# A change to a kernel

A Trainium2 kernel in raw Bass. Each change is traced through the code before it is run; then its result is given, and at the end why.

## The inputs

From the reference program:

~~~python
D_MODEL = 1024
BATCH = 1
SEQ = 256
DEPTH = 2
HEAD_DIM = 64
N_HEADS = D_MODEL // HEAD_DIM
N_MIXERS = 4
GROUP_HEADS = N_HEADS // N_MIXERS
GROUP_WIDTH = GROUP_HEADS * HEAD_DIM
D_FF = 4 * D_MODEL
NORM_EPS = 1e-6
Q_BLOCK = 128
NEG_INF = -1e30
FORCE = 1e30
TINY = 1e-30
N_BUCKETS = 32
MAX_DISTANCE = 128
N_BIAS_HEADS = 3 * GROUP_HEADS
MOBA_BLOCK = 256
MOBA_TOPK = 3
MOBA_Q_CHUNK = 64
NSA_KV_DIM = HEAD_DIM
CMP_LEN = 32
CMP_STRIDE = 16
CMP_HIDDEN = 256
SLC_LEN = 64
SLC_TOPN = 4
WINDOW = 512
DIFF_HALF = HEAD_DIM // 2
SPLIT_SIZES = ((GROUP_WIDTH,) * 3
               + (GROUP_WIDTH,) * 3
               + (GROUP_WIDTH,)
               + (NSA_KV_DIM,) * 6
               + (3 * GROUP_HEADS,)
               + (GROUP_WIDTH,) * 3)
D_IN = sum(SPLIT_SIZES)
GRID_W = 64
CTX_LEN = 256
N_MIXERS_2 = 3
CHUNK = 64
EPS = 1e-6
ALPHA = (2 * DEPTH) ** 0.25
BETA = (8 * DEPTH) ** -0.25
M_INNER = 2 * D_MODEL
M_HEADS = 4
M_DV = M_INNER // M_HEADS
M_DQK = M_DV // 2
def setup_inputs(seed=0):
    out = dict(first_inputs(seed))
    for name, value in second_inputs(seed + 1).items():
        if name != "x":
            out[name + "_2"] = value
    return out
def setup_inputs(seed=0):
    import zlib
    import numpy as np
    out = dict(_drawn_inputs(seed))
    spreads = {}
    factors = {'cmp_pos_k': 8.0,
     'cmp_pos_v': 3.117,
     'diff_lambda': 3.555,
     'ada_b_2': 5.054,
     'ffn_conv_b_2': 8.0,
     'm_conv_b_2': 8.0,
     'm_w_gates_2': 3.162,
     'm_norm_g_2': 8.0,
     'a_w_dq_2': 8.0,
     'a_q_norm_2': 8.0,
     'a_w_uq_2': 8.0,
     'a_w_dkv_2': 3.552,
     'a_kv_norm_2': 8.0,
     'a_w_out_2': 3.721}
    for name, (base, spread) in spreads.items():
        noise = np.random.default_rng([zlib.crc32(name.encode()), seed]).standard_normal(out[name].shape)
        drawn = base * np.exp(spread * noise) if base else spread * noise
        out[name] = jnp.asarray(drawn.astype(out[name].dtype))
    for name, factor in factors.items():
        out[name] = (out[name] * factor).astype(out[name].dtype)
    return out
~~~

## The kernel

This version passes the check below. Parts that the changes do not touch are left out, as marked.

~~~python
import math
from contextlib import ExitStack
import numpy as np
import concourse.bass as bass
from concourse import mybir
P = 128
F32 = mybir.dt.float32
ALU = mybir.AluOpType
ACT = mybir.ActivationFunctionType
AX = mybir.AxisListType.X
D = 1024
KD = D // P
T = 256
T2 = 2 * T
LAT = T
DEPTH = 2
EPS = 1e-6
# ... lines 18 to 20 left out
SLOT = 2048
R = 2
BANKS = 8
# ... lines 24 to 28 left out
ALPHA = (2 * DEPTH) ** 0.25
# ... lines 30 to 32 left out
MK = 16
# ... lines 34 to 39 left out
        self.at, self.n = {}, 0
    def add(self, name, count=1):
        self.at[name] = self.n
        self.n += count
    def __call__(self, name, i=0):
        return self.at[name] + i
def units():
# ... lines 47 to 57 left out
    for h in range(4):
        for c in range(2):
            out.append(dict(kind="df", h=h, q=10 + h // 2, k=12 + h // 2, r=64 * (h % 2) + 32 * c, kk=32, v=("vn", 2),
                            bias=8 + h, first=c == 0, last=c == 1, chunk=6 + h // 2, row=64 * (h % 2), c=c))
# ... lines 62 to 64 left out
FR = mybir.dt.float32r
# ... lines 66 to 98 left out
def consts_layout():
    p = Plan()
    p.add("ident", 128)
    p.add("ones", 128)
    p.add("rope", 256)
# ... lines 104 to 109 stand in the diff
CON = consts_layout()
class Group:
    def __init__(self, name, tickets, K, T_, src, natural=False, fresh=None):
        self.fresh = fresh
        self.name, self.tickets, self.K, self.T, self.src, self.natural = name, tickets, K, T_, src, natural
        across = tickets // (T_ // P) * 4 if natural else tickets
        self.kc = next(c for c in (8, 4, 2) if c * across <= SLOT // P)
# ... lines 117 to 128 left out
        g.w0, g.s0, g.q0 = self.n, len(self.split), self.q
# ... lines 130 to 177 left out
def ticket_plan():
# ... lines 179 to 215 left out
    for h in range(MH):
# ... lines 217 to 220 left out
        n.add(("m_den", h))
        n.add(("m_rec", h), 2)
# ... lines 223 to 233 stand in the diff
    n.add("a_dq", 3)
    n.add("a_kvn")
# ... lines 236 to 240 left out
    for i in range(2 * AH + 4):
        if i < 2 * AH:
            n.add(("aS", i))
        if 0 <= i - 2 < 2 * AH:
            n.add(("aPT", i - 2))
# ... lines 246 to 256 stand in the diff
    return n
ST = stream_plan()
N = ticket_plan()
def W(name, i=0):
    return ST.w[name] + i
def G(*name):
    return ST.g[name if len(name) > 1 else name[0]]
# ... lines 264 to 266 left out
    def __call__(self, sem, more=1):
        self.n[id(sem)] = self.n.get(id(sem), 0) + more
        return self.n[id(sem)]
def build(nc, tokens, stream, side, params, params1, consts, onehot, out, scratch):
    with ExitStack() as ctx:
        def sb(name, shape):
            return ctx.enter_context(nc.sbuf_tensor(name, shape, F32))
        def sem(name):
            return ctx.enter_context(nc.semaphore(name))
        bank = [ctx.enter_context(nc.psum_tensor(f"bank{i}", [P, 512], F32)) for i in range(BANKS)]
        ring = sb("ring", [P, R, SLOT])
        ws = ctx.enter_context(nc.sbuf_tensor("ws", [P, 2, 2, SLOT], FR))
# ... lines 279 to 282 left out
        slot_done = sem("slot_done")
        x_high = sem("input_high_ready")
        x_done = sem("input_split")
        chunk_done = sem("chunk_multiplied")
        bank_full = [sem(f"bank_full{i}") for i in range(BANKS)]
        bank_free = [sem(f"bank_free{i}") for i in range(BANKS)]
        xT = sb("xT", [P, KD, T2])
        hT = sb("hT", [P, KD, T2])
        par = sb("par", [P, PAR.n])
        con = sb("con", [P, CON.n])
        eps = sb("eps", [P, 1])
        one = sb("one", [P, 1])
        stat = sb("stat", [P, 2, T2])
        A1 = MIXER
        arena = sb("arena", [P, A1])
        def region(off, shape):
            n = int(np.prod(shape))
            ap = arena[:, off:off + n]
            if len(shape) == 2:
                ap = ap.rearrange("p (a b) -> p a b", a=shape[0])
            if len(shape) == 3:
                ap = ap.rearrange("p (a b c) -> p a b c", a=shape[0], b=shape[1])
            return ap
        def par_at(name, i=0, n=1):
            return par[:, PAR(name, i):PAR(name, i) + n]
# ... lines 308 to 310 left out
        ones = con_at("ones", 128)
# ... lines 312 to 325 left out
        bias = region(o("bias"), (12, 384))
# ... lines 327 to 347 left out
        halves = par1_at("halves", 0, 128)
# ... lines 349 to 354 stand in the diff
            o.add(name, n)
# ... lines 356 to 358 left out
        xc = region(o("xc"), (MK, T2))
# ... lines 360 to 363 left out
        grow = region(o("P"), (6, T2))
# ... lines 365 to 370 stand in the diff
        ffa = region(o("xc") + KD * T2, (NFF, T2))
        o = Plan()
        for name, n in (("ckv", 2 * T2), ("cq", 3 * T), ("kr", T2), ("rt", 2 * T), ("kn", AH * T2), ("v", 4 * D), ("qn", AH * T),
                        ("qr", AH * T), ("oT", AH * T), ("ap", 3 * T2), ("apt", 2 * 4 * T), ("ast", 16 * 4),
# ... lines 375 to 390 left out
        osb = region(o("osb"), (2, D))
# ... lines 392 to 403 left out
        ln_ready = sem("layer_norm_ready")
# ... lines 405 to 413 left out
        dve_own, act_own = sem("dve_own"), sem("act_own")
        small_ready = sem("small_constants_ready")
        cbias_ready = sem("compressed_bias_ready")
        sq_ready = sem("squares_ready")
        rstd_ready = sem("rstd_ready")
# ... lines 419 to 424 stand in the diff
        exp_ready = sem("exp_ready")
# ... lines 426 to 436 left out
        out_copied = sem("out_copied")
        def ps(n, lo=0, hi=512):
            return bank[n % BANKS][:, lo:hi]
# ... lines 440 to 446 left out
        def split_x(q, i):
            return xs[:, i, ST.chunks[q][3] * T:ST.chunks[q][3] * T + ST.chunks[q][0].T]
# ... lines 449 to 458 left out
        def _(sp):
# ... lines 460 to 473 left out
            sp.dma_start(tz, bass.AP(tensor=hnd, offset=4 * 512, ap=[[1, P], [512, 4], [1, 353]])).then_inc(dma_bias, 16)
            def load(w):
                sp.wait_ge(slot_done, w - R + 1)
                sp.dma_start(ring[:, w % R, :], stream[w]).then_inc(slot_full[w % R], 16)
            def load_span(first, end):
                with sp.Fori(0, (end - first) // R) as turn:
                    for i in range(R):
                        sp.wait_ge(slot_done, turn * R + (first + i - R + 1))
# ... lines 482 to 485 left out
            def load_side(l, j):
                n = N(("rms1", l)) if j < SIDE else N(("hid", l)) if j < SIDE + CMP_W else N(("ada", l, j - SIDE - CMP_W))
                sp.wait_ge(bank_full[n % BANKS], n // BANKS + 1)
                sp.dma_start(side_slots[:, side_at(j), :], side[SIDE_W * l + j]).then_inc(side_full[side_at(j)], 16)
            at = R
            for l in range(DEPTH):
# ... lines 492 to 497 left out
                at = ST.w[("out", l)] + R
                for w in range(first + 2 * CMP_W, at):
                    load(w)
# ... lines 501 to 509 stand in the diff
            mm = nc.tensor.matmul
            def slot(w, kc):
                n = SLOT // kc
                return ring[:, w % R, 0:kc * n].rearrange("p (k n) -> p k n", k=kc)
# ... lines 514 to 516 left out
            def linear(g, first=0, end=None):
                N0 = N(g.name)
                for k in range(first, g.K if end is None else end):
                    w, j, q = g.w0 + k // g.kc, k % g.kc, g.q0 + k
                    if j == 0:
                        pe.wait_ge(slot_done, w + 1)
                    pe.wait_ge(x_done, q + 1)
                    cols = SLOT // g.kc
                    a = [ws[:, (g.s0 + k // g.kc) % 2, i, j * cols:(j + 1) * cols] for i in range(2)]
                    x = [split_x(q, i) for i in range(2)]
                    for p in range(g.tickets):
                        n = N0 + p
                        if k == 0:
                            if n >= BANKS:
                                pe.wait_ge(bank_free[n % BANKS], n // BANKS)
                        for i, (wi, xi) in enumerate(((0, 0), (0, 1), (1, 0))):
                            first, last = k == i == 0, k == g.K - 1 and i == 2
                            if not g.natural:
                                ins = mm(ps(n, 0, g.T), a[wi][:, p * P:(p + 1) * P], x[xi], start=first, stop=last)
                            else:
                                nh = g.tickets // (g.T // P)
                                width = 396 if nh == 2 and g.T == T and p % 2 else 512
                                ins = mm(ps(n, 0, width), x[xi][:, (p // nh) * P:(p // nh + 1) * P],
                                         a[wi][:, (p % nh) * 512:(p % nh) * 512 + width], start=first, stop=last)
                        if k == g.K - 1:
# ... lines 542 to 547 stand in the diff
                for _ in range(count):
                    mm(ps(n, at, at + cols), ones, con[:, 0:cols], start=True, stop=True)
            def sum_squares(n, src, chunks, cols, stationary, by_chunk=False):
                if not by_chunk:
                    pe.wait_ge(sq_ready, seen(sq_ready))
                if n >= BANKS:
                    pe.wait_ge(bank_free[n % BANKS], n // BANKS)
                for k in range(chunks):
                    if by_chunk:
                        pe.wait_ge(sq_ready, seen(sq_ready))
                    ins = mm(ps(n, 0, cols), stationary, src(k), start=(k == 0), stop=(k == chunks - 1))
                ins.then_inc(bank_full[n % BANKS], 1)
# ... lines 560 to 566 left out
            mm(bank[n % BANKS][0:12, :], par1[0:33, PAR1("table"):PAR1("table") + 12], oh, start=True, stop=True).then_inc(bank_full[n % BANKS], 1)
# ... lines 568 to 728 left out
            for h in range(MH):
# ... lines 730 to 762 left out
                for z in range(2):
# ... lines 764 to 767 left out
                    mm(ps(n), ident[0:64, r:r + 1].to_broadcast([64, P]), rows[0:64, 2, :], start=True, stop=True).then_inc(bank_full[n % BANKS], 1)
                linear(G("m_og", h), 5)
                pe.wait_ge(W_ready, seen(W_ready))
                for e in range(4):
# ... lines 772 to 774 left out
                    for st_ in range(4):
                        ins = mm(ps(n, T_AT[st_], T2), mv[:, st_, h * T2 + e * P:h * T2 + (e + 1) * P],
                                 mP[:, 0, OFF[st_]:OFF[st_] + T2 - T_AT[st_]], start=(st_ == 0), stop=(st_ == 3))
                    ins.then_inc(bank_full[n % BANKS], 1)
# ... lines 779 to 803 stand in the diff
            keep_warm(N("a_qn"), T, T, 4)
            sum_squares(N("a_qn"), lambda k: cks[:, k, 0:T], 3, T, ones)
            keep_warm(N("a_ukv"), T, T, 6)
            linear(G("a_ukv"))
# ... lines 808 to 810 left out
            pe.wait_ge(bank_free[N("a_dkv", 2) % BANKS], N("a_dkv", 2) // BANKS + 1)
# ... lines 812 to 814 left out
            for i in range(2 * AH + 4):
                if i < 2 * AH:
# ... lines 817 to 824 left out
                    mm(ps(n), qr[0:64, h, t * P:(t + 1) * P], krope[0:64, :], start=False, stop=True).then_inc(bank_full[n % BANKS], 1)
# ... lines 826 to 834 left out
                if i >= 4 and i % 2 == 0 and (i - 4) // 2 < AH:
# ... lines 836 to 840 left out
                    pe.wait_ge(bank_free[N(("aPT", 2 * h + 1)) % BANKS], N(("aPT", 2 * h + 1)) // BANKS + 1)
# ... lines 842 to 863 stand in the diff
            own = Count()
# ... lines 865 to 871 left out
            def weights_to(s_):
                while fed["w"] <= s_:
# ... lines 874 to 878 left out
                    for half in range(2):
                        c = slice(half * SLOT // 2, (half + 1) * SLOT // 2)
                        do(ws[:, i % 2, 0, c], ring[:, w % R, c], ACT.Copy).then_inc(w_high, 1)
                    fed["w"] += 1
            def feed_to(q_):
                while fed["q"] <= q_:
                    q = fed["q"]
                    g, k, _, _, before = ST.chunks[q]
                    s_ = g.s0 + k // g.kc
                    weights_to(s_)
                    if g.src == "ffa":
                        act_.wait_ge(ffa_ready, NFF * g.name[1] + k + 1)
                    elif g.fresh is not None:
                        act_.wait_ge(h_ready, KD * g.fresh + k + 1)
                    if before is not None:
                        act_.wait_ge(*chunk_end(before))
                    do(split_x(q, 0), source(g, k), ACT.Copy).then_inc(x_high, 1)
                    fed["q"] += 1
                    if (k % g.kc == 1 or k == g.K - 1) and follows(s_):
                        weights_to(s_ + 1)
# ... lines 899 to 907 left out
            def rstd(n, cols, count):
                act_.wait_ge(bank_full[n % BANKS], n // BANKS + 1)
                do(stat[:, 1, 0:cols], ps(n, 0, cols), ACT.Ln, bias=eps[:, :], scale=1.0 / count).then_inc(bank_free[n % BANKS], 1)
                act_.wait_ge(bank_free[n % BANKS], n // BANKS + 1)
                do(stat[:, 0, 0:cols], stat[:, 1, 0:cols], ACT.Exp, scale=-0.5).then_inc(rstd_ready, 1)
# ... lines 913 to 916 left out
                do(xT[:, k, :], ps(N("xT", k)), ACT.Copy).then_inc(bank_free[N("xT", k) % BANKS], 1)
            act_.wait_ge(bank_free[N("xT", KD - 1) % BANKS], N("xT", KD - 1) // BANKS + 1)
            for l in range(DEPTH):
# ... lines 920 to 925 left out
                for i in range(2):
                    g = G("proj", l, i)
                    feed(g, 1)
                    for p in range(g.tickets):
                        n = N(g.name) + p
                        act_.wait_ge(bank_full[n % BANKS], n // BANKS + 1)
                        piece = 8 * i + p
# ... lines 933 to 961 left out
                for i in range(NU + 3):
# ... lines 963 to 993 left out
                    if 0 <= i - 2 < NU:
# ... lines 995 to 999 left out
                        else:
                            do(ptb[:, j % 2, :], ps(n, 0, 384), ACT.Copy).then_inc(bank_free[n % BANKS], 1)
                    if 0 <= i - 3 < NU and UNITS[i - 3]["last"]:
                        u, n = UNITS[i - 3], N(("O", l, i - 3))
                        act_.wait_ge(bank_full[n % BANKS], n // BANKS + 1)
                        half = slice(u["row"], u["row"] + 64)
                        do(mixed[half, u["chunk"], :], bank[n % BANKS][half, 0:T], ACT.Copy).then_inc(bank_free[n % BANKS], 1)
# ... lines 1007 to 1024 left out
                feed(G("down", l))
            norm_squares(("down", DEPTH - 1))
# ... lines 1027 to 1032 stand in the diff
                return do(dst, ps(n, 0, cols), ACT.Identity, scale=w[:, 1:2], bias=b)
            for i in range(5):
                if i < 4:
                    nxt = G("m_up", i)
                for k in range(KD):
                    if i < 4:
                        feed_to(nxt.q0 + k)
                    if i and 1 <= k < 3:
                        for p in range(2 * k - 2, 2 * k):
# ... lines 1042 to 1047 left out
                            do(xm[:, j, :], ps(n), ACT.Copy).then_inc(bank_free[n % BANKS], 1)
                    if i and 2 <= k < 6:
                        j = 4 * (i - 1) + k - 2
                        act_.wait_ge(conv_ready, seen(conv_ready))
                        do(xc[:, j, :], mqk[:, j % 4, :], ACT.Silu).then_inc(silu_ready, 1)
# ... lines 1053 to 1056 left out
            do(grow[64:128, 1, :], grow[64:128, 0, :], ACT.Abs).then_inc(act_own, 1)
            act_.wait_ge(act_own, own(act_own))
            do(grow[64:128, 1, :], grow[64:128, 1, :], ACT.Exp, scale=-1.0).then_inc(act_own, 1)
# ... lines 1060 to 1064 left out
            for h in range(MH):
# ... lines 1066 to 1070 left out
                if h == 0:
                    n = N("m_aT")
                    act_.wait_ge(bank_full[n % BANKS], n // BANKS + 1)
                    do(aT.rearrange("p a b -> p (a b)"), ps(n, 0, 256), ACT.Copy).then_inc(bank_free[n % BANKS], 1)
            for h in range(MH):
# ... lines 1076 to 1086 left out
                for j in range(4):
                    n = N(("m_qk", h), j)
                    act_.wait_ge(bank_full[n % BANKS], n // BANKS + 1)
                    (do(mqk[:, j, :], ps(n), ACT.Copy, scale=1.0 if j < 2 else 1.0 / 16)).then_inc(bank_free[n % BANKS], 1)
# ... lines 1091 to 1097 left out
                do(mqk.rearrange("p a b -> p (a b)"), hs[:, 4 * h:4 * h + 4, :].rearrange("p a b -> p (a b)"), ACT.Square
                   ).then_inc(sq_ready, 1)
# ... lines 1100 to 1110 stand in the diff
                    last = i == groups
                    nxt = G("ffn_out", l) if last else G("ffn_in", l, i)
                    before = G("ffn_in", l, i - 1).tickets // 2 if i else 0
                    start = int(l == 0 and not last)
                    for k in range(KD):
                        feed_to(nxt.q0 + k)
                        for p in range(before):
# ... lines 1118 to 1124 left out
                            centre_tap(ctmp[:, j % 4, lo:], n, T2 - lo, par_at(("fconv_w", l), 3 * j, 3),
                                       par_at(("fconv_b", l), j)).then_inc(centre_ready, 1)
                            do(graw[:, j % 4, lo:], ps(n, 0, T2 - lo), ACT.Copy).then_inc(bank_free[n % BANKS], 1)
                            n += 1
                            act_.wait_ge(bank_full[n % BANKS], n // BANKS + 1)
                            do(fup[:, j % 4, lo:], ps(n, 0, T2 - lo), ACT.Copy).then_inc(bank_free[n % BANKS], 1)
# ... lines 1131 to 1135 left out
                        if i == 1 and k >= 6:
                            scale_residual((5, 7)[l], lo, k - 6)
# ... lines 1138 to 1146 stand in the diff
                act_.wait_ge(bank_full[n % BANKS], n // BANKS + 1)
                do(ckv[:, j, :], ps(n), ACT.Copy).then_inc(bank_free[n % BANKS], 1)
            act_.wait_ge(bank_free[n % BANKS], n // BANKS + 1)
            do(cks[:, 0:2, :], ckv, ACT.Square).then_inc(sq_ready, 1)
            feed(G("a_dq"))
            for j in range(3):
                n = N("a_dq", j)
                act_.wait_ge(bank_full[n % BANKS], n // BANKS + 1)
                do(cq[:, j, :], ps(n, 0, T), ACT.Copy).then_inc(bank_free[n % BANKS], 1)
            act_.wait_ge(bank_free[n % BANKS], n // BANKS + 1)
            rstd(N("a_kvn"), T2, T2 // 2)
            do(cks[:, :, 0:T], cq, ACT.Square).then_inc(sq_ready, 1)
# ... lines 1159 to 1161 left out
            for h in range(AH):
                n = N("a_ukv", h)
                act_.wait_ge(bank_full[n % BANKS], n // BANKS + 1)
                do(kn[:, h, :], ps(n), ACT.Copy).then_inc(bank_free[n % BANKS], 1)
            act_.wait_ge(ckn_ready, 2)
            feed(G("a_v"), 1)
            for t in range(4):
                for c in range(2):
                    n = N("a_v", 2 * t + c)
                    act_.wait_ge(bank_full[n % BANKS], n // BANKS + 1)
                    do(av[:, t, c * T2:(c + 1) * T2], ps(n), ACT.Copy).then_inc(bank_free[n % BANKS], 1)
# ... lines 1173 to 1175 left out
            for h in range(AH):
                n = N(("a_uq", 0), h)
                act_.wait_ge(bank_full[n % BANKS], n // BANKS + 1)
                do(qn[:, h, :], ps(n, 0, T), ACT.Copy).then_inc(bank_free[n % BANKS], 1)
            feed(G("a_uq", 1))
            for i in range(2 * AH + 4):
# ... lines 1182 to 1186 left out
                if 0 <= i - 2 < 2 * AH:
# ... lines 1188 to 1190 left out
                    do(apt[:, (j // 2) % 2, :, (j % 2) * P:(j % 2 + 1) * P], ps(n).rearrange("p (a b) -> p a b", a=4),
                               ACT.Copy).then_inc(bank_free[n % BANKS], 1)
                if i >= 4 and i % 2 == 0 and (i - 4) // 2 < AH:
                    h = (i - 4) // 2
                    n = N(("aO", h))
                    act_.wait_ge(bank_full[n % BANKS], n // BANKS + 1)
# ... lines 1197 to 1211 stand in the diff
            own = Count()
            v = nc.vector
            stt = v.scalar_tensor_tensor
            fed = {"w": 0, "q": 0}
            def weights_to(s_):
                while fed["w"] <= s_:
                    i = fed["w"]
                    w = ST.split[i][0]
                    for half in range(2):
                        c = slice(half * SLOT // 2, (half + 1) * SLOT // 2)
                        dve.wait_ge(w_high, 2 * i + half + 1)
                        ins = v.tensor_tensor(ws[:, i % 2, 1, c], ring[:, w % R, c], ws[:, i % 2, 0, c].bitcast(F32), ALU.subtract)
                    ins.then_inc(slot_done, 1)
                    fed["w"] += 1
            def feed_to(q_):
                while fed["q"] <= q_:
                    q = fed["q"]
                    g, k, _, _, before = ST.chunks[q]
                    s_ = g.s0 + k // g.kc
                    weights_to(s_)
                    if g.src == "ffa":
                        dve.wait_ge(ffa_ready, NFF * g.name[1] + k + 1)
                    elif g.fresh is not None:
                        dve.wait_ge(h_ready, KD * g.fresh + k + 1)
                    dve.wait_ge(x_high, q + 1)
                    v.tensor_tensor(split_x(q, 1), source(g, k), split_x(q, 0).bitcast(F32),
                                    ALU.subtract).then_inc(x_done, 1)
                    fed["q"] += 1
                    if (k % g.kc == 1 or k == g.K - 1) and follows(s_):
                        weights_to(s_ + 1)
# ... lines 1242 to 1258 left out
            for l in range(DEPTH):
# ... lines 1260 to 1326 left out
                for i in range(NU + 1):
# ... lines 1328 to 1346 left out
                    if i < NU:
                        n = N(("S", l, i))
                        scale = u["kk"] ** -0.5
# ... lines 1350 to 1360 left out
                            stt(s, ps(n, 0, 384), scale, bias[:, u["bias"], :], ALU.mult, ALU.add).then_inc(bank_free[n % BANKS], 1)
# ... lines 1362 to 1437 left out
            def modulate(l, part, k, segs=(0, 1)):
                for seg in segs:
                    t = slice(seg * T, seg * T + T)
                    ins = v.tensor_scalar(hT[:, k, t], xT[:, k, t], mod_at(l, part + 1, k, seg), mod_at(l, part, k, seg),
                                          ALU.mult, ALU.add)
                ins.then_inc(h_ready, 1)
# ... lines 1444 to 1514 left out
            for h in range(MH):
# ... lines 1516 to 1560 left out
                stt(rows[0:64, 2, :], dn, -1.0, rows[0:64, 1, :], ALU.mult, ALU.max).then_inc(dve_own, 1)
# ... lines 1562 to 1578 left out
                for e in range(4):
                    n = N(("m_PV", h), e)
                    dve.wait_ge(bank_full[n % BANKS], n // BANKS + 1)
                    dve.wait_ge(bank_free[N(("m_og", h), e) % BANKS], N(("m_og", h), e) // BANKS + 1)
# ... lines 1583 to 1591 stand in the diff
                    for seg in segs:
                        t = slice(seg * T, seg * T + T)
                        ins = stt(xT[:, g, t], ps(n, (seg - segs[0]) * T, (seg - segs[0] + 1) * T), mod_at(l, part, g, seg),
# ... lines 1595 to 1619 stand in the diff
                for i in range(groups + 1):
                    last = i == groups
                    nxt = G("ffn_out", l) if last else G("ffn_in", l, i)
                    before = G("ffn_in", l, i - 1).tickets // 2 if i else 0
                    for k in range(KD):
# ... lines 1625 to 1631 left out
                        if 3 <= k < 3 + before:
                            j = per * (i - 1) + k - 3
                            n = N(G("ffn_in", l, i - 1).name) + 2 * (k - 3) + 1
                            dve.wait_ge(act_silu, seen(act_silu))
# ... lines 1636 to 1646 stand in the diff
            rope = con_at("rope", 256)
            def rotate(dst, n, lo):
                v.tensor_tensor(rt[0:64, 0, :], bank[n % BANKS][0:64, lo:lo + T], rope[0:64, :], ALU.mult)
                v.tensor_tensor(rt[0:64, 1, :], bank[n % BANKS][64:128, lo:lo + T], rope[64:128, :], ALU.mult).then_inc(dve_own, 1)
# ... lines 1651 to 1656 left out
            dve.wait_ge(rstd_ready, seen(rstd_ready))
# ... lines 1658 to 1661 left out
            dve.wait_ge(rstd_ready, seen(rstd_ready))
# ... lines 1663 to 1670 left out
            for i in range(2 * AH + 1):
# ... lines 1672 to 1676 left out
                if i < 2 * AH:
# ... lines 1678 to 1681 left out
                    v.tensor_scalar(ast[:, i, 1:2], ast[:, i, 0:1], A_SCALE, None, ALU.mult).then_inc(amax_ready, 1)
                if i:
                    j = i - 1
                    dve.wait_ge(bank_free[N(("aS", j)) % BANKS], N(("aS", j)) // BANKS + 1)
# ... lines 1686 to 1696 stand in the diff
    def put(name, a):
        c[:, CON(name):CON(name) + a.shape[1]] = a
    put("ident", np.eye(P))
    put("ones", np.ones((P, P)))
# ... lines 1701 to 1705 left out
    put("tri", np.concatenate([np.where(keys >= p, 0.0, -NEG), np.where(keys <= p, 0.0, -NEG)], 1))
    pick = np.zeros((P, 127))
# ... lines 1708 to 1713 stand in the diff
    cos = [np.cos(a) for a in ang for _ in range(2)]
    sin = [sign * np.sin(a) for a in ang for sign in (-1, 1)]
    put("rope", np.concatenate(cos + sin, 0))
# ... lines 1717 to 1722 left out
def cols(v):
    return np.asarray(v).reshape(-1, P).T
def pack_params1(x, strict, cmask):
    a = np.zeros((P, PAR1.n), np.float32)
    def put(name, v):
        v = np.asarray(v)
        a[:v.shape[0], PAR1(name):PAR1(name) + v.shape[1]] = v
# ... lines 1730 to 1743 left out
def pack_params(x):
    a = np.zeros((P, PAR.n), np.float32)
    def put(name, v):
        v = np.asarray(v)
        a[:v.shape[0], PAR(name):PAR(name) + v.shape[1]] = v
    for l in range(DEPTH):
        put(("g_attn", l), cols(x["norm_attn"][l]))
        put(("g_mlp", l), cols(x["norm_mlp"][l]))
        put(("subln", l), np.tile(x["diff_subln"][l], 2)[:, None])
# ... lines 1753 to 1772 left out
def pack_stream(x):
    s = np.zeros((ST.n, P, SLOT), np.float32)
    side = np.zeros((DEPTH * SIDE_W, P, SLOT), np.float32)
    def put(w, a, kc=None, s=s):
        k = a.shape[0] // P
        full = np.zeros((kc or k, P, SLOT // (kc or k)), np.float32)
        full[:k, :, :a.shape[1]] = a.reshape(k, P, a.shape[1])
        s[w] = full.transpose(1, 0, 2).reshape(P, SLOT)
# ... lines 1781 to 1786 left out
    for l in range(DEPTH):
# ... lines 1788 to 1790 left out
        kc, vc, ks, vs, kw, vw = (c(1792 + 64 * i, 64) for i in range(6))
# ... lines 1792 to 1859 left out
~~~

## The check

Each version is built for the chip and then run in the instruction-level simulator with its race detector on. The run must end, and the outputs must be finite and agree with the reference within bounds. A version can fail by a data race, a semaphore race, a deadlock, NaN or inf, wrong values, a read of memory that it has not written, or a refusal by the build. The simulator fills memory that was never written with NaN and refuses most reads of bytes that still belong to an earlier tile.

## Change 1, to the kernel above

~~~diff
--- before.py
+++ after.py
@@ -104,6 +104,7 @@
     p.add("tri", 256)
     p.add("pick", 127)
     p.add("strips", 2)
+    p.add("sums", 2)
     return p
 PAR = params_layout()
 PAR1 = params1_layout()
@@ -223,11 +224,13 @@
         n.add(("m_PV", h), 4)
         n.add(("m_rms", h))
     n.add("m_out", 8)
+    n.add(("part", 0))
     n.add(("mean", 0))
     n.add(("var", 0))
     for i in range(NFF // 2):
         n.add(("ffn_in", 0, i), 4)
     n.add(("ffn_out", 0), 8)
+    n.add(("part", 1))
     n.add(("mean", 1))
     n.add(("var", 1))
     n.add("a_dkv", 3)
@@ -246,11 +249,13 @@
         if i >= 4 and i % 2 == 0 and (i - 4) // 2 < AH:
             n.add(("aO", (i - 4) // 2))
     n.add("a_out", 8)
+    n.add(("part", 2))
     n.add(("mean", 2))
     n.add(("var", 2))
     for i in range(6):
         n.add(("ffn_in", 1, i), 8 if i < 5 else 4)
     n.add(("ffn_out", 1), 8)
+    n.add(("part", 3))
     n.add(("mean", 3))
     n.add(("var", 3))
     n.add("oT", 4)
@@ -349,6 +354,7 @@
         mod = sb("mod", [P, DEPTH, 96])
         cs = sb("cs", [P, KD, 32])
         scrap = sb("scrap", [P, DEPTH])
+        fold = sb("fold", [P, 6, KD])
         o = Plan()
         for name, n in (("xm", MK * T2), ("xc", MK * T2), ("v", MK * T2), ("qk", 4 * T2), ("P", 6 * T2),
                         ("rows", 3 * T2), ("aT", 4 * 64)):
@@ -365,6 +371,7 @@
         rows = region(o("rows"), (3, T2))
         aT = region(o("aT"), (4, 64))
         sq2 = region(o("xc"), (KD, T2))
+        psum = region(o("xc") + KD * T2, (T2,))
         ctmp = region(o("xm"), (4, T2))
         graw = region(o("xm") + 4 * T2, (4, T2))
         fup = region(o("xm") + 8 * T2, (4, T2))
@@ -419,6 +426,10 @@
         h_ready = sem("h_ready")
         centred_ready = sem("centred_ready")
         scaled_ready = sem("residual_scaled")
+        msq_ready = sem("squared_mean_ready")
+        var_ready = sem("variance_ready")
+        z_ready = sem("normalized_ready")
+        fold_ready = sem("folded_scales_ready")
         x3_ready = sem("x3_ready")
         hid_ready = sem("hidden_ready")
         logits_ready = sem("logits_ready")
@@ -501,9 +512,11 @@
                 for j in range(CMP_W, SIDE_W):
                     load_side(l, j)
             load_span(at, ST.n)
-            sp.wait_ge(out_copied, 1)
-            sp.dma_start(out.rearrange("b (a p) d -> p (b a) d", p=P), osb).then_inc(dma_out, 16)
-            sp.wait_ge(dma_out, 16)
+            for c in range(2):
+                f = slice(c * T2, c * T2 + T2)
+                sp.wait_ge(out_copied, c + 1)
+                sp.dma_start(out.rearrange("b (a p) d -> p (b a) d", p=P)[:, :, f], osb[:, :, f]).then_inc(dma_out, 16)
+            sp.wait_ge(dma_out, 32)
         @block.tensor
         def _(pe):
             seen = Count()
@@ -542,6 +555,53 @@
                             ins.then_inc(bank_full[n % BANKS], 1)
                         elif p == g.tickets - 1:
                             ins.then_inc(chunk_done, 1)
+            def summed_tail(g, i, lo):
+                N0, k0 = N(g.name), g.K - 2
+                w, cols = g.w0 + k0 // g.kc, SLOT // g.kc
+                n_part = N(("part", i))
+                def piece(p, k):
+                    a = [ws[:, (g.s0 + k // g.kc) % 2, j, (k % g.kc) * cols + p * P:(k % g.kc) * cols + p * P + P] for j in range(2)]
+                    x = [split_x(g.q0 + k, j) for j in range(2)]
+                    mm(ps(N0 + p, 0, g.T), a[0], x[0], start=False, stop=False)
+                    mm(ps(N0 + p, 0, g.T), a[0], x[1], start=False, stop=False)
+                    return mm(ps(N0 + p, 0, g.T), a[1], x[0], start=False, stop=k == g.K - 1)
+                def sums(p):
+                    pe.wait_ge(sq_ready, seen(sq_ready, 2))
+                    if p == 0:
+                        pe.wait_ge(bank_free[n_part % BANKS], n_part // BANKS)
+                    for c in range(4):
+                        src = (xT, sq2)[c % 2][:, p + c // 2, lo:]
+                        ins = mm(bank[n_part % BANKS][32 * c:32 * c + 32, 0:g.T], ones[:, 0:32], src,
+                                 start=p == 0, stop=p == KD - 2)
+                    return ins
+                pe.wait_ge(slot_done, w + 1)
+                pe.wait_ge(x_done, g.q0 + k0 + 1)
+                for p in range(3):
+                    piece(p, k0)
+                pe.wait_ge(x_done, g.q0 + k0 + 2)
+                for p in range(KD):
+                    if p >= 3:
+                        ins = piece(p, k0)
+                        if p == KD - 1:
+                            ins.then_inc(chunk_done, 1)
+                    n = N0 + p
+                    piece(p, k0 + 1).then_inc(bank_full[n % BANKS], 1)
+                    if p == 4:
+                        sums(0)
+                    if p == 6:
+                        sums(2)
+                sums(4)
+                sums(6).then_inc(bank_full[n_part % BANKS], 1)
+                pe.wait_ge(bank_free[n_part % BANKS], n_part // BANKS + 1)
+                for j, name in enumerate(("mean", "var")):
+                    n = N((name, i))
+                    pe.wait_ge(bank_free[n % BANKS], n // BANKS)
+                    mm(ps(n, 0, g.T), con[:, CON("sums") + j:CON("sums") + j + 1].to_broadcast([P, P]), psum[:, 0:g.T],
+                       start=True, stop=True).then_inc(bank_full[n % BANKS], 1)
+            def summed_linear(name, i, lo):
+                g = G(*name)
+                linear(g, 0, g.K - 2)
+                summed_tail(g, i, lo)
             def keep_warm(n, at, cols, count):
                 if n >= BANKS:
                     pe.wait_ge(bank_free[n % BANKS], n // BANKS)
@@ -779,25 +839,14 @@
             keep_warm(N(("m_rms", MH - 1)), T, T, 4)
             sum_squares(N(("m_rms", MH - 1)), lambda k: mqk[:, k, :], 4, T2, ones)
             keep_warm(N("m_out"), T, T, 11)
-            linear(G("m_out"))
-            def layer_norm(i, lo, name):
-                n = N(("mean", i))
-                if n >= BANKS:
-                    pe.wait_ge(bank_free[n % BANKS], n // BANKS)
-                for k in range(KD):
-                    pe.wait_ge(bank_free[N(name, k) % BANKS], N(name, k) // BANKS + 1)
-                    ins = mm(ps(n, 0, T2 - lo), ones, xT[:, k, lo:], start=(k == 0), stop=(k == KD - 1))
-                ins.then_inc(bank_full[n % BANKS], 1)
-                sum_squares(N(("var", i)), lambda k: sq2[:, k, lo:], KD, T2 - lo, ones, True)
+            summed_linear(("m_out",), 0, 0)
             def ffn(l):
                 for i in range((NFF // 2, 6)[l]):
                     linear(G("ffn_in", l, i))
-                linear(G("ffn_out", l))
-            layer_norm(0, 0, "m_out")
-            keep_warm(N(("ffn_in", 0, 0)), T, T, 9)
+                summed_linear(("ffn_out", l), 2 * l + 1, (0, LAT)[l])
+            keep_warm(N(("ffn_in", 0, 0)), T, T, 11)
             ffn(0)
-            layer_norm(1, 0, ("ffn_out", 0))
-            keep_warm(N("a_dkv"), T, T, 9)
+            keep_warm(N("a_dkv"), T, T, 11)
             linear(G("a_dkv"))
             linear(G("a_dq"))
             sum_squares(N("a_kvn"), lambda k: cks[:, k, :], 2, T2, ones)
@@ -842,22 +891,22 @@
                     for t in range(4):
                         ins = mm(ps(n, 0, T), av[:, t, h * P:(h + 1) * P], apt[:, h % 2, t, :], start=(t == 0), stop=(t == 3))
                     ins.then_inc(bank_full[n % BANKS], 1)
-            linear(G("a_out"))
-            layer_norm(2, LAT, "a_out")
-            keep_warm(N(("ffn_in", 1, 0)), T, T, 6)
+            summed_linear(("a_out",), 2, LAT)
+            keep_warm(N(("ffn_in", 1, 0)), T, T, 8)
             ffn(1)
-            layer_norm(3, LAT, ("ffn_out", 1))
-            keep_warm(N("oT"), T, T, 14)
-            pe.wait_ge(ln_ready, KD * 2 * DEPTH)
-            for t in range(2):
-                for c in range(2):
-                    n = N("oT", 2 * t + c)
-                    if n >= BANKS:
-                        pe.wait_ge(bank_free[n % BANKS], n // BANKS)
-                    for k in range(4):
+            keep_warm(N("oT"), T, T, 12)
+            for c in range(2):
+                for t in range(2):
+                    n = N("oT", 2 * c + t)
+                    pe.wait_ge(bank_free[n % BANKS], n // BANKS)
+                for k in range(4):
+                    pe.wait_ge(ln_ready, 4 * c + k + 1)
+                    for t in range(2):
+                        n = N("oT", 2 * c + t)
                         ins = nc.tensor.transpose(ps(n, k * P, (k + 1) * P), xT[:, 4 * c + k, LAT + t * P:LAT + (t + 1) * P],
                                                   ident)
-                    ins.then_inc(bank_full[n % BANKS], 1)
+                        if k == 3:
+                            ins.then_inc(bank_full[n % BANKS], 1)
         @block.scalar
         def _(act_):
             seen = Count()
@@ -1027,6 +1076,11 @@
             rstd(N("rmsf"), T, D)
             def scale_residual(fresh, lo, half):
                 act_.wait_ge(h_ready, KD * (fresh + 1))
+                if fresh > 4:
+                    for k in range(half * KD // 2, (half + 1) * KD // 2):
+                        ins = do(xT[:, k, lo:], xT[:, k, lo:], ACT.Identity, scale=fold[:, 4, k:k + 1], bias=fold[:, 5, k:k + 1])
+                    ins.then_inc(scaled_ready, 1)
+                    return
                 x = xT[:, half * KD // 2:(half + 1) * KD // 2, lo:]
                 do(x, x, ACT.Copy, scale=ALPHA).then_inc(scaled_ready, 1)
             def centre_tap(dst, n, cols, w, b):
@@ -1100,11 +1154,34 @@
             rstd(N(("m_rms", MH - 1)), T2, T2)
             act_.wait_ge(hs_ready, 2 * MH)
             feed(G("m_out"))
-            def layer_norm(i, lo):
+            def layer_norm(i, lo, name, g=None):
+                cols = T2 - lo
                 for k in range(KD):
-                    act_.wait_ge(centred_ready, KD * i + k + 1)
+                    act_.wait_ge(bank_free[N(name, k) % BANKS], N(name, k) // BANKS + 1)
                     squares(sq2[:, k, lo:], xT[:, k, lo:])
-                rstd(N(("var", i)), T2 - lo, D)
+                n = N(("part", i))
+                act_.wait_ge(bank_full[n % BANKS], n // BANKS + 1)
+                do(psum[:, 0:cols], ps(n, 0, cols), ACT.Copy).then_inc(bank_free[n % BANKS], 1)
+                n = N(("mean", i))
+                act_.wait_ge(bank_full[n % BANKS], n // BANKS + 1)
+                do(stat[:, 1, 0:cols], ps(n, 0, cols), ACT.Square, scale=1.0 / D).then_inc(msq_ready, 1)
+                act_.wait_ge(var_ready, i + 1)
+                do(stat[:, 1, 0:cols], stat[:, 0, 0:cols], ACT.Ln).then_inc(act_own, 1)
+                act_.wait_ge(act_own, own(act_own))
+                do(stat[:, 0, 0:cols], stat[:, 1, 0:cols], ACT.Exp, scale=-0.5).then_inc(rstd_ready, 1)
+                act_.wait_ge(fold_ready, i + 1)
+                for k in range(KD):
+                    act_.wait_ge(z_ready, KD * i + k + 1)
+                    if i == 3:
+                        do(xT[:, k, lo:], xT[:, k, lo:], ACT.Identity, scale=fold[:, 4, k:k + 1], bias=fold[:, 5, k:k + 1]
+                           ).then_inc(ln_ready, 1)
+                        continue
+                    for seg in range(lo // T, 2):
+                        t = slice(seg * T, seg * T + T)
+                        ins = do(hT[:, k, t], xT[:, k, t], ACT.Identity, scale=fold[:, 1 - seg, k:k + 1],
+                                 bias=fold[:, 3 - seg, k:k + 1])
+                    ins.then_inc(h_ready, 1)
+                    feed_to(g.q0 + k)
             def ffn(l, lo):
                 groups, per = ((NFF // 2, 2), (6, 4))[l]
                 for i in range(groups + 1):
@@ -1138,9 +1215,9 @@
                     if last:
                         exp_ln_tables()
                         feed(nxt)
-            layer_norm(0, 0)
+            layer_norm(0, 0, "m_out", G("ffn_in", 0, 0))
             ffn(0, 0)
-            layer_norm(1, 0)
+            layer_norm(1, 0, ("ffn_out", 0), G("a_dkv"))
             feed(G("a_dkv"), 2)
             for j in range(2):
                 n = N("a_dkv", j)
@@ -1197,15 +1274,15 @@
                     do(aoT[:, h, :], ps(n, 0, T), ACT.Copy).then_inc(bank_free[n % BANKS], 1)
             act_.wait_ge(bank_free[N(("aO", AH - 1)) % BANKS], N(("aO", AH - 1)) // BANKS + 1)
             feed(G("a_out"))
-            layer_norm(2, LAT)
+            layer_norm(2, LAT, "a_out", G("ffn_in", 1, 0))
             ffn(1, LAT)
-            layer_norm(3, LAT)
-            for t in range(2):
-                for c in range(2):
-                    n = N("oT", 2 * t + c)
+            layer_norm(3, LAT, ("ffn_out", 1))
+            for c in range(2):
+                for t in range(2):
+                    n = N("oT", 2 * c + t)
                     act_.wait_ge(bank_full[n % BANKS], n // BANKS + 1)
                     ins = do(osb[:, t, c * T2:(c + 1) * T2], ps(n), ACT.Copy)
-            ins.then_inc(out_copied, 1)
+                ins.then_inc(out_copied, 1)
         @block.vector
         def _(dve):
             seen = Count()
@@ -1583,9 +1660,23 @@
                     v.tensor_tensor(hs[:, 4 * h + e, :], ps(n), og[:, e, :], ALU.mult).then_inc(bank_free[n % BANKS], 1)
             for half in range(2):
                 normed_head(MH - 1, half)
-            def residual2(name, l, part, segs):
+            def folded(i, l, s_, mod_by):
+                g, b = par_at(("ln_g", l, s_), 0, KD), par_at(("ln_b", l, s_), 0, KD)
+                if mod_by:
+                    for seg in range(2):
+                        at = 2 * KD * mod_by[1] + 1 - seg
+                        shift, scale = (mod[:, mod_by[0], c:c + 2 * KD - 1:2] for c in (at, at + 2 * KD))
+                        v.tensor_tensor(fold[:, 1 - seg, :], scale, g, ALU.mult)
+                        v.tensor_tensor(fold[:, 3 - seg, :], scale, b, ALU.mult).then_inc(dve_own, 1)
+                        dve.wait_ge(dve_own, own(dve_own))
+                        v.tensor_tensor(fold[:, 3 - seg, :], fold[:, 3 - seg, :], shift, ALU.add)
+                scale = ALPHA if mod_by else 1.0
+                v.tensor_scalar(fold[:, 4, :], g, scale, None, ALU.mult)
+                v.tensor_scalar(fold[:, 5, :], b, scale, None, ALU.mult).then_inc(fold_ready, 1)
+            def residual2(name, l, part, segs, i, s_, mod_by):
+                dve.wait_ge(scaled_ready, seen(scaled_ready, 2))
+                folded(i, l, s_, mod_by)
                 feed(G(*name) if isinstance(name, tuple) else G(name))
-                dve.wait_ge(scaled_ready, seen(scaled_ready, 2))
                 for g in range(KD):
                     n = N(name, g)
                     dve.wait_ge(bank_full[n % BANKS], n // BANKS + 1)
@@ -1595,25 +1686,32 @@
                                   xT[:, g, t], ALU.mult, ALU.add)
                     ins.then_inc(bank_free[n % BANKS], 1)
                 dve.wait_ge(bank_free[n % BANKS], n // BANKS + 1)
-            def layer_norm(i, l, s_, lo, mod_by=None, g=None):
-                n = N(("mean", i))
+            def layer_norm(i, lo, g=None):
+                n, cols = N(("mean", i)), T2 - lo
+                def centre(k):
+                    return stt(xT[:, k, lo:], ps(n, 0, cols), -1.0 / D, xT[:, k, lo:], ALU.mult, ALU.add).then_inc(centred_ready, 1)
                 dve.wait_ge(bank_full[n % BANKS], n // BANKS + 1)
-                for k in range(KD):
-                    stt(xT[:, k, lo:], ps(n, 0, T2 - lo), -1.0 / D, xT[:, k, lo:], ALU.mult, ALU.add).then_inc(centred_ready, 1)
-                dve.wait_ge(centred_ready, own(centred_ready, KD))
-                v.tensor_copy(scrap[:, 0:1], ps(n, 0, 1)).then_inc(bank_free[n % BANKS], 1)
+                centre(0)
+                m = N(("var", i))
+                dve.wait_ge(bank_full[m % BANKS], m // BANKS + 1)
+                dve.wait_ge(msq_ready, i + 1)
+                stt(stat[:, 0, 0:cols], ps(m, 0, cols), 1.0 / D, stat[:, 1, 0:cols], ALU.mult, ALU.subtract
+                    ).then_inc(bank_free[m % BANKS], 1)
+                dve.wait_ge(bank_free[m % BANKS], m // BANKS + 1)
+                v.tensor_scalar(stat[:, 0, 0:cols], stat[:, 0, 0:cols], 0.0, EPS, ALU.max, ALU.add).then_inc(var_ready, 1)
+                centre(1)
+                centre(2)
                 dve.wait_ge(rstd_ready, seen(rstd_ready))
                 for k in range(KD):
-                    stt(xT[:, k, lo:], xT[:, k, lo:], par_at(("ln_g", l, s_), k), stat[:, 0, 0:T2 - lo], ALU.mult, ALU.mult
-                        ).then_inc(dve_own, 1)
+                    dve.wait_ge(centred_ready, KD * i + k + 1)
+                    v.tensor_tensor(xT[:, k, lo:], xT[:, k, lo:], stat[:, 0, 0:cols], ALU.mult).then_inc(z_ready, 1)
+                    if k + 3 < KD:
+                        centre(k + 3)
+                    if k + 3 == KD:
+                        dve.wait_ge(centred_ready, KD * i + KD)
+                        v.tensor_copy(scrap[:, 0:1], ps(n, 0, 1)).then_inc(bank_free[n % BANKS], 1)
                     if k and g:
                         feed_to(g.q0 + k - 1)
-                    dve.wait_ge(dve_own, own(dve_own))
-                    v.tensor_scalar(xT[:, k, lo:], xT[:, k, lo:], par_at(("ln_b", l, s_), k), None, ALU.add
-                                    ).then_inc(ln_ready, 1)
-                    if g:
-                        dve.wait_ge(ln_ready, own(ln_ready))
-                        modulate(*mod_by, k, (0, 1) if lo == 0 else (1,))
             def ffn(l, segs):
                 lo = segs[0] * T
                 groups, per = ((NFF // 2, 2), (6, 4))[l]
@@ -1636,11 +1734,11 @@
                             dve.wait_ge(bank_free[n % BANKS], n // BANKS + 1)
                             v.tensor_tensor(ffa[:, j, lo:], ctmp[:, j % 4, lo:], fup[:, j % 4, lo:], ALU.mult
                                             ).then_inc(ffa_ready, 1)
-            residual2("m_out", 0, 2, (0, 1))
-            layer_norm(0, 0, 0, 0, (0, 3), G("ffn_in", 0, 0))
+            residual2("m_out", 0, 2, (0, 1), 0, 0, (0, 3))
+            layer_norm(0, 0, G("ffn_in", 0, 0))
             ffn(0, (0, 1))
-            residual2(("ffn_out", 0), 0, 5, (0, 1))
-            layer_norm(1, 0, 1, 0, (1, 0), G("a_dkv"))
+            residual2(("ffn_out", 0), 0, 5, (0, 1), 1, 1, (1, 0))
+            layer_norm(1, 0, G("a_dkv"))
             feed(G("a_dkv"), 2)
             n = N("a_dkv", 2)
             dve.wait_ge(bank_full[n % BANKS], n // BANKS + 1)
@@ -1686,11 +1784,11 @@
                     v.reciprocal(ast[:, j, 3:4], ast[:, j, 2:3]).then_inc(dve_own, 1)
                     dve.wait_ge(dve_own, own(dve_own))
                     v.tensor_scalar(ap_[:, j % 3, :], ap_[:, j % 3, :], ast[:, j, 3:4], None, ALU.mult).then_inc(ap_ready, 1)
-            residual2("a_out", 1, 2, (1,))
-            layer_norm(2, 1, 0, LAT, (1, 3), G("ffn_in", 1, 0))
+            residual2("a_out", 1, 2, (1,), 2, 0, (1, 3))
+            layer_norm(2, LAT, G("ffn_in", 1, 0))
             ffn(1, (1,))
-            residual2(("ffn_out", 1), 1, 5, (1,))
-            layer_norm(3, 1, 1, LAT)
+            residual2(("ffn_out", 1), 1, 5, (1,), 3, 1, None)
+            layer_norm(3, LAT)
 def pack_constants():
     p = np.arange(P)[:, None]
     c = np.zeros((P, CON.n), np.float32)
@@ -1708,6 +1806,9 @@
     pick[:, 63] = 1
     put("pick", pick)
     put("strips", np.tile(np.eye(32, 2), (4, 1)))
+    sums = np.zeros((P, 2))
+    sums[[0, 64], 0] = sums[[32, 96], 1] = 1.0
+    put("sums", sums)
     t = np.arange(T)
     inv = np.float32(10000.0) ** (-np.arange(16, dtype=np.float32) / np.float32(16))
     ang = [(c.astype(np.float32)[None, :] * inv[:, None]).astype(np.float32) for c in (t // 64, t % 64)]
~~~

### Trace

1. The hunks, in order.
   - Constants gain `sums` (2 columns). Tickets gain `("part", i)` ahead of each `mean`/`var`. `fold` is [P, 6, KD], and `psum` lies at `xc + KD*T2`.
   - Four semaphores are new: `msq_ready`, `var_ready`, `z_ready`, `fold_ready`.
   - The output leaves in two DMAs, gated by `out_copied` 1 and 2.
   - PE gets `summed_tail`, new `keep_warm` counts, and `oT` with c as the outer loop.
   - ACT gets a folded `scale_residual` and a `layer_norm` that writes hT and increments `h_ready`.
   - DVE gets `folded`, `residual2` and a new `layer_norm`. `sums` is packed on the host.

2. Does `sums` in `summed_tail` build the right totals? Quadrant c takes `(xT, sq2)[c % 2]` at chunk `p + c // 2`. Quadrants 0 and 64 hold x for even and odd chunks; 32 and 96 hold squares. `start=p == 0` clears one quadrant each; the Trainium skill's PSUM page says the zero region is bank by quadrant, so the four groups stay independent. Column 0 of `sums` picks rows 0 and 64, column 1 picks rows 32 and 96. The totals are right.

3. Can PE block in the tail? Call the output tickets B..B+7. Then part is B+8 (bank of B+0), mean B+9 (bank of B+1), var B+10 (bank of B+2). `sums(0)` comes after p=4, when bank_full of B..B+4 has been raised. DVE residuals 0 and 1 and ACT squares 0 and 1 need only these, and the last pair comes after p=7. No cycle arises here.

4. Is chunk release preserved? `linear` stops at K-2, the tail raises `chunk_done` once for K-2, and K-1 is marked by `bank_full`, as before. With 8 tickets `kc` is 2 because 2*8 <= 16. K is 16, 22 or 8, so both tail chunks share one weight slot and one `slot_done` wait suffices.

5. Does `psum` overwrite live data? It aliases `ffa[0]`. ACT writes it after `bank_full` of part, which follows every `x_done` of the group. PE reads it before mean and var are full, and DVE waits for var before later ffa writes. In the attention layout the place falls in qn (from 21.5*T2 to 25.5*T2 with AH = 8), whose readers precede `a_out`. Closed.

6. Is `stat` ordered? ACT writes `stat[:, 1]` and raises `msq_ready`; DVE waits i+1, writes `stat[:, 0]`, waits on its own `bank_free`, then raises `var_ready`; ACT waits i+1. The later Exp raises `rstd_ready`. These links hold.

7. ACT `Square` and DVE `centre(0)` both read the mean bank after the same `bank_full`. What orders them? Nothing: `msq_ready` is waited for only after `centre(0)`. The PSUM page counts two engines' reads of one bank and quadrant as a collision on the chip. Both only read, so the bytes cannot race; whether the simulator reports this is not shown. It remains a possible fault.

8. Is `fold` safe? `folded(i)` runs after `scaled_ready` grows by 2, so ACT's earlier reads are complete. Strides `c:c + 2*KD - 1:2` give 8 entries. Folded scale g*scale and bias b*scale+shift match the removed affine and modulate. ACT waits for `fold_ready` i+1.

9. When is the mean bank released? Formerly DVE centred all eight chunks and released it before any `feed_to`. Now
   `if k + 3 == KD: ... v.tensor_copy(scrap[:, 0:1], ps(n, 0, 1)).then_inc(bank_free[n % BANKS], 1)`
   puts the release at k=5, after the feeds of k=1..4. Does any of those feeds need PE to pass this bank?

10. For i=0 the next group has 4 tickets, B+11..B+14, on the banks of B+3..B+6. For i=1 `a_dkv` has 3, on banks of B+3..B+5. Neither touches the mean bank, so these two close.

11. For i=2 `("ffn_in", 1, 0)` has 8 tickets, B+11..B+18. Ticket p=6 is B+17, and 17-8 = 9, the mean bank. In `linear`, at k=0, PE executes `pe.wait_ge(bank_free[n % BANKS], n // BANKS)` for p=6. PE therefore cannot finish chunk q0 until DVE issues the k=5 release.

12. The feeds by hand, kc=2, K=8, weight slots s0..s0+3 in two `ws` buffers.
   - ACT k=0: z 0, hT 0, split q0. Its weights are already prefetched or go into a buffer that `a_out` has left.
   - ACT k=1: split q0+1, then `weights_to(s0 + 1)`; that buffer belonged to `a_out`'s final slot, done.
   - ACT k=2: split q0+2.
   - ACT k=3: split q0+3 and `x_high`; `k % g.kc == 1` holds, so `weights_to(s0 + 2)` follows. Its target `ws[:, i % 2, ...]` is the buffer of s0, which PE reads for q0 and q0+1. ACT must wait for q0+1 to be multiplied.
   - DVE k=4: z 4, `centre(7)`, then `feed_to(g.q0 + 3)`. It splits q0+3, then enters `weights_to(s0 + 2)` and waits `w_high, 2 * i + half + 1`, which ACT has not raised.
   - DVE k=5, with the release, is never reached.

13. Does something else open this ring? PE needs bank_free from DVE k=5; DVE k=4 needs w_high from ACT; ACT needs PE past q0+1. The x buffers do not help, since the block is on the weight buffer. The bodies of `follows` and of ACT's buffer wait (lines 874 to 878) are left out. The buffer wait is needed by the two-way `ws`. If `follows` held back the in-group prefetch, DVE would reach k=5 first. The condition `k % g.kc == 1` is there precisely for that prefetch, and slots inside one group are consecutive.

14. Are the remaining places sound? `ln_ready` is raised only for i=3, and PE waits 1..8 to match. The two output DMAs touch disjoint halves and the wait is 32 in total. `h_ready` now comes from ACT, after DVE's earlier increments have been waited for. Growth is 200 bytes per partition.

15. The ring in steps 11 to 13 closes on every schedule once the in-group prefetch is taken, while the read pair in step 7 is only a possible report. The forecast is a hang in the third layer norm, at the first feed-forward group of layer 1.

Verdict before the run: it deadlocks (chance of passing: 23 in 100).

### Result

The version failed with a data race.

~~~text
PsumBankConflict: PSUM bank conflict (core 0): Activation READ(bank5) and the earlier DVE READ(bank5) both use PSUM bank 5, partitions 0-31, and nothing orders them: the earlier instruction is DVE instruction #1632 and engine Activation is only synchronized with DVE instructions through #1631.
Prior Instruction I-22018 : DVE TensorScalarPtr wait:S[bank_full5]>=61 out=[dt.float32@xT_set:[[4096, 128], [1, 512]]] in=[dt.float32@bank5_set:[[512, 128], [1, 512]], -0.0009765625, dt.float32@xT_set:[[4096, 128], [1, 512]]] op0=AluOpType.mult reverse0=False op1=AluOpType.add reverse1=False apply_transpose=False is_tensor_scalar_addr=False is_scalar_tensor_tensor=True is_tensor_tensor_scan=False negate_second_output=False  update:S[centred_ready]++1
Current Instruction I-17397 : ACT Activation wait:S[bank_full5]>=61 out=[dt.float32@stat_set+512:[[1024, 128], [1, 512]]] in=[dt.float32@bank5_set:[[512, 128], [1, 512]], 0, 0.0009765625, 0] func=ActivationFunctionType.Square  update:S[squared_mean_ready]++1
~~~

## Trying a fix

Step 7: both bank5 reads wait only for `bank_full5>=61`: DVE #1632 is `centre(0)`, scale -0.0009765625; the ACT read is the `Square`. `msq_ready` must be awaited before `centre(0)`. Steps 11 to 13 likely hide a hang; feeds must follow the mean bank's release.

~~~diff
--- before.py
+++ after.py
@@ -1692,8 +1692,8 @@
                     return stt(xT[:, k, lo:], ps(n, 0, cols), -1.0 / D, xT[:, k, lo:], ALU.mult, ALU.add).then_inc(centred_ready, 1)
                 dve.wait_ge(bank_full[n % BANKS], n // BANKS + 1)
+                dve.wait_ge(msq_ready, i + 1)
                 centre(0)
                 m = N(("var", i))
                 dve.wait_ge(bank_full[m % BANKS], m // BANKS + 1)
-                dve.wait_ge(msq_ready, i + 1)
                 stt(stat[:, 0, 0:cols], ps(m, 0, cols), 1.0 / D, stat[:, 1, 0:cols], ALU.mult, ALU.subtract
                     ).then_inc(bank_free[m % BANKS], 1)
@@ -1711,5 +1711,5 @@
                         dve.wait_ge(centred_ready, KD * i + KD)
                         v.tensor_copy(scrap[:, 0:1], ps(n, 0, 1)).then_inc(bank_free[n % BANKS], 1)
-                    if k and g:
+                    if k + 3 >= KD and g:
                         feed_to(g.q0 + k - 1)
             def ffn(l, segs):
~~~

ACT raises `msq_ready` on the `Square` itself, without needing DVE's centring, so the moved wait orders every centring read after it and adds no cycle. Feeds now start at k=5, after the release; DVE reaches it without needing ACT's weight splits, and `feed_to` catches up the skipped chunks in order. No count or space changes. The remaining risk is an unprinted aliasing reader, or another fault in later layer norms, which the early stop hid. Chance of passing: 82 in 100.

The patched version passed the check.

The run confirms that `msq_ready` ahead of `centre(0)` cures the conflict; it was not run on a chip. The feed hunk over-orders. It rests on left-out lines, and no run tested it alone. The cause's "feeds must follow the mean bank's release" is too strong: by step 12 only DVE's feed at k=4 of the norm `i` = 2 would block. The patch gives up DVE's feeds between centrings at k=1 to 4 in three norms; ACT's feeds stay where they were.

## Why change 1 failed

The deciding rule is in the Trainium skill's PSUM page and in the message: two engines may not use one bank and quadrant unordered, reads against reads included. Before the change only DVE read the mean bank; ACT took its squares from `xT` and its `rstd` input from the var bank, so no such pair existed.

A chip could be harmed too where the two reads overlap in time: the PSUM page measured `PSUM_COLLISION`, status 1004 and mostly wrong data for ScalarE reads against VectorE reads.

The trace in hindsight. Step 7 found the exact pair and then set it aside: "Both only read, so the bytes cannot race; whether the simulator reports this is not shown." The check counts a PSUM bank conflict as a data race, so the missing order was already a failure.

Step 15 ranked wrongly. It called the pair "only a possible report", although nothing orders it on any schedule. The 512 columns of the reported reads place it in a norm with `lo` = 0, so `i` is 0 or 1, before the ring claimed at `i` = 2. Step 15 also made the ring its forecast although step 13 had left it hanging on `follows` and an ACT buffer wait that are not printed.

The ring's ticket count stands: mean is B+9 and p=6 is B+17, the same bank. The failing run stopped earlier, and in the patched version DVE releases the bank before any of its own feeds inside the norm, so neither run shows whether the hang was real.

To carry over. When a change gives a second engine a read of a PSUM bank, check that a semaphore orders it against the first engine's accesses to the same bank and quadrant, reads included; a shared `bank_full` wait orders neither. Rank such a pair by where it first executes, ahead of a hang in a later layer.
